# Hybrid block: RWKV, LRU and dilated attention mixers, then an MLP

A Trainium2 kernel in Tile, and a series of changes to it. Each change is traced through the code, then its result is given.

The kernel normalises the input into float32r high and low parts `hh` and `hl`, runs three mixers (`lru`, `rwkv`, `attention`), gates and projects their outputs, and ends in `tail` with the output projection and a squared-ReLU MLP. `load_w` brings a weight in through a `wraw` tile and splits it into `whi` and `wlo`; `mm3` forms each product from three matmuls that accumulate in one PSUM tile. `gemm_pieces` is a generator that loads one weight at its first step, unless it is handed one as `w`, and yields after each half of the sequence. In `rwkv`, `take` draws steps from the generators `streams`, `values` and `qks` between the phases of the recurrence, so the order of these calls fixes the code order of the loads and of the PSUM tiles of tag `g`. Tracked reads and writes order the engines, and each tag has a fixed number of slots, freed when every access of the tile in them is done.

## The inputs

The reference program's inputs, by name, type and shape:

~~~text
x: float32 [1, 1024, 1024]
rel_bias: float32 [32, 12]
norm_mix_g: float32 [1, 1024]
w_in: float32 [1, 1024, 8224]
rwkv_mu: float32 [1, 1824]
rwkv_w0: float32 [1, 512]
rwkv_w_up: float32 [1, 64, 512]
rwkv_a0: float32 [1, 512]
rwkv_a_up: float32 [1, 64, 512]
rwkv_g_up: float32 [1, 160, 512]
rwkv_k_k: float32 [1, 512]
rwkv_k_a: float32 [1, 512]
rwkv_r_k: float32 [1, 8, 64]
rwkv_ln_g: float32 [1, 512]
rwkv_ln_b: float32 [1, 512]
proj_a: float32 [1, 512, 1024]
conv_w: float32 [1, 4, 512]
conv_b: float32 [1, 512]
lru_wa: float32 [1, 8, 64, 64]
lru_ba: float32 [1, 512]
lru_wx: float32 [1, 8, 64, 64]
lru_bx: float32 [1, 512]
lru_lambda: float32 [1, 512]
proj_b: float32 [1, 512, 1024]
q_norm_g: float32 [1, 64]
k_norm_g: float32 [1, 64]
proj_c: float32 [1, 256, 1024]
w_out: float32 [1, 1024, 1024]
norm_mlp_g: float32 [1, 1024]
mlp_up: float32 [1, 1024, 4096]
mlp_down: float32 [1, 4096, 1024]
~~~

## The kernel

This version passes the check below. Parts that the changes do not touch are left out, as marked.

~~~python
import math
from contextlib import ExitStack, nullcontext
import numpy as np
import concourse.bass as bass
import concourse.tile as tile
from concourse import mybir
from concourse._compat import with_exitstack
F32 = mybir.dt.float32
F32R = mybir.dt.float32r
AF = mybir.ActivationFunctionType
ALU = mybir.AluOpType
AX = mybir.AxisListType
PSUM = bass.MemoryType.PSUM
DRAM = bass.MemoryType.DRAM
P = 128
T = 1024
D = 1024
KT = D // P
H = 512
DFF = 4096
RW = 512
LW = 512
KAPPA = math.exp(-0.5)
GN_EPS = 64e-5
RMS_EPS = 1e-6
NEG = -1e30
C_R, C_K, C_V, C_W, C_G = 0, 512, 1024, 1536, 1664
C_BX, C_BY, C_Q, C_KK, C_VV, C_Z = 1824, 2336, 2848, 3616, 4384, 5152
DILS = (1, 4, 8)
C_R_COLS = 320
N_BUCKETS = 32
MAX_DISTANCE = 2048
EW = 384
def _bucket(d):
    me = N_BUCKETS // 2
    d = np.maximum(d, 0)
    large = me + (
        np.log(np.maximum(d, 1).astype(np.float32) / np.float32(me))
        / np.float32(math.log(MAX_DISTANCE / me))
        * np.float32(N_BUCKETS - me)
    ).astype(np.int32)
    large = np.minimum(large, N_BUCKETS - 1)
    return np.where(d < me, d, large)
def shape_consts():
# ... lines 45 to 60 left out
    for gi, dil in enumerate(DILS):
        valid = (rel >= 0) & (rel <= 128) if gi < 2 else (rel >= 0) & (rel < 128) & (rel % 2 == 0)
        oh = np.zeros((33, EW), np.float32)
        bk = _bucket(np.maximum(rel, 0) * dil)
        oh[bk[valid], u[valid]] = 1
        oh[32, ~valid] = NEG
        a[:, gi * EW : (gi + 1) * EW] = oh
    return g, r, a
PAR_ROWS = {}
# ... lines 70 to 82 left out
N_PAR_A, N_PAR = _par_layout()
def inv_sqrt(nc, dst, src, scale, eps, v, y, t):
    V = nc.vector
    V.tensor_scalar(v, src, scale, eps, ALU.mult, ALU.add)
    nc.scalar.activation(y, v, AF.Sqrt)
    V.reciprocal(y, y)
    V.tensor_tensor(t, y, y, ALU.mult)
    V.tensor_tensor(t, t, v, ALU.mult)
    V.tensor_scalar(t, t, -0.5, 1.5, ALU.mult, ALU.add)
    V.tensor_tensor(dst, y, t, ALU.mult)
def spread(S, dst, src):
    for h in range(2):
        s = src(h)
        n = dst.shape[1]
        S.dma_start(dst[64 * h : 64 * h + 64, :], bass.AP(tensor=s.tensor, offset=s.offset, ap=[[0, 64], [1, n]]))
@with_exitstack
def hybrid_block(ctx, tc, io, out, dbg=None):
    nc = tc.nc
    V, A, G, S, PE = nc.vector, nc.scalar, nc.gpsimd, nc.sync, nc.tensor
    dbg = dbg or {}
    cp = ctx.enter_context(tc.tile_pool(name="cp", bufs=1))
    wp = ctx.enter_context(tc.tile_pool(name="wp", bufs=1))
    dr = ctx.enter_context(tc.tile_pool(name="dr", bufs=1, space=DRAM))
    pg = ctx.enter_context(tc.tile_pool(name="pg", bufs=2, space=PSUM))
    pw = ctx.enter_context(tc.tile_pool(name="pw", bufs=1, space=PSUM))
    def psum(tag, bufs, name):
        return pw.tile([P, 512], F32, tag=tag, name=name, bufs=bufs)
    ya_d = dr.tile([RW, T], F32, name="ya_d")
    yb_d = dr.tile([LW, T], F32, name="yb_d")
    yc_d = dr.tile([P, T], F32, name="yc_d")
    eb_d = dr.tile([3, 12, EW], F32, name="eb_d")
    bias_d = dr.tile([3, 4, P, EW], F32, name="bias_d")
    ss_d = dr.tile([3, 8, T], F32, name="ss_d")
    rk_d = dr.tile([3, 64, P], F32, name="rk_d")
    cw_d = dr.tile([2, 3, 16, P], F32, name="cw_d")
    v_d = dr.tile([3, 8, P, 256], F32, name="v_d")
    qk_d = dr.tile([3, 2, 2, P, T], F32, name="qk_d")
    io = dict(io)
    io["st_d"] = dr.tile([3, 2, 32, P], F32, name="st_d")
    io["mg_d"] = [dr.tile([KT, P, T], F32, name=f"mg{b}_d") for b in range(2)]
    hpool = tc.tile_pool(name="hT", bufs=1)
    hp = hpool.__enter__()
    hh_t = hp.tile([P, KT, T], F32R, name="hh")
    hl_t = hp.tile([P, KT, T], F32R, name="hl")
    n1 = tc.tile_pool(name="n1", bufs=2)
    np1 = n1.__enter__()
    x2d = io["x"][0]
    xts = []
    def load_x(i):
        xts.append(np1.tile([P, D], F32, tag="xt", name=f"xt{i}", bufs=KT))
        S.dma_start(xts[i], x2d[i * P : (i + 1) * P, :])
    load_x(0)
    cg = cp.tile([P, 258], F32, name="cg")
# ... lines 136 to 139 left out
    par = cp.tile([P, N_PAR], F32, name="par")
    der = cp.tile([P, 64], F32, name="der")
    sst = cp.tile([P, 3, 2, 2, 2, 8], F32, name="sst")
# ... lines 143 to 145 left out
    def load_pars(name, n0, n1, srcs, engine):
        stg = np1.tile([n1 - n0, P], F32, name=f"stg_{name}")
        V.memset(stg, 0.0)
        for key, off, ap in srcs:
            r0 = PAR_ROWS[key] - n0
            engine.dma_start(stg[r0 : r0 + ap.shape[0], off : off + ap.shape[1]], ap)
        def finish():
            pps = pg.tile([P, 512], F32, tag="g", name=f"pps_{name}")
            PE.transpose(pps[:, : n1 - n0], stg, ident[: n1 - n0, : n1 - n0])
            V.tensor_copy(par[:, n0:n1], pps[:, : n1 - n0])
        return finish
# ... lines 157 to 161 left out
    def pc(key, i=0, n=P):
        return par[0:n, PAR_ROWS[key] + i : PAR_ROWS[key] + i + 1]
    def prange(key, n):
        return par[:, PAR_ROWS[key] : PAR_ROWS[key] + n]
    def omu(i, n=P):
        return der[0:n, i : i + 1]
    def tiny_rsqrt(pool, dst, src, scale, eps, shape, nm, bufs=2):
        tmp = [pool.tile(shape, F32, tag=f"rs_{t}", name=f"rs{t}_{nm}", bufs=bufs) for t in "vyt"]
        inv_sqrt(nc, dst, src, scale, eps, *tmp)
    def load_w(src, shape, nm):
        raw = wp.tile(shape, F32, tag="wraw", name=f"wr_{nm}", bufs=2)
        S.dma_start(raw, src)
        hi = wp.tile(shape, F32R, tag="whi", name=f"wh_{nm}", bufs=3)
        lo = wp.tile(shape, F32R, tag="wlo", name=f"wl_{nm}", bufs=3)
        A.copy(hi, raw)
        G.tensor_tensor(lo, raw, hi, ALU.subtract)
        return hi, lo
    def mm3(ps, pairs, first=True, last=True):
        n = len(pairs)
        for i, (lh, ll, rh, rl) in enumerate(pairs):
            PE.matmul(ps, lh, rh, start=first and i == 0, stop=False)
            PE.matmul(ps, lh, rl, start=False, stop=False)
            PE.matmul(ps, ll, rh, start=False, stop=last and i == n - 1)
    def load_cols(w2d, c0, n, nm):
        return load_w(w2d[:, c0 : c0 + n].rearrange("(k p) c -> p k c", p=P), [P, KT, n], nm)
    def gemm_pieces(w2d, c0, n, hh, hl, nm, evac, w=None):
        hi, lo = w or load_cols(w2d, c0, n, nm)
        for hf in range(2):
            ps = pg.tile([P, 512], F32, tag="g", name=f"g_{nm}_{hf}")
            mm3(ps[:n, :], [(hi[:, k, :], lo[:, k, :], hh[hf][:, k, :], hl[hf][:, k, :]) for k in range(KT)])
            evac(ps, hf)
            yield
    def norm_tile(pool, xt, nm, bufs=2):
        xn = pool.tile([P, D], F32, tag="nxn", name=f"xn_{nm}", bufs=bufs)
        ss = pool.tile([P, 1], F32, tag="nss", name=f"ss_{nm}", bufs=2)
        rs = pool.tile([P, 1], F32, tag="nrs", name=f"rs_{nm}", bufs=2)
        A.activation(xn, xt, AF.Square, accum_out=ss)
        tiny_rsqrt(pool, rs, ss, 1.0 / D, RMS_EPS, [P, 1], nm)
        V.tensor_scalar(xn, xt, rs, None, ALU.mult)
        return xn
    def norm_split(xns, gkey, hh, hl, ks, nm):
        for k in ks:
            ps = psum("w", 2, f"nt_{nm}{k}")
            for i in range(4):
                PE.transpose(ps[:, i * P : (i + 1) * P], xns[i][:, k * P : (k + 1) * P], ident)
            gcol = pc(gkey, k)
            last = A.activation(hh[:, k, :], ps, AF.Copy, scale=gcol)
            V.scalar_tensor_tensor(hl[:, k, :], ps, gcol, hh[:, k, :], ALU.mult, ALU.subtract)
        return last
# ... lines 211 to 214 left out
    def norm_half(hf):
        xns = [norm_tile(np1, xts[i], f"m{i}", 4) for i in range(4 * hf, 4 * hf + 4)]
        return norm_split(xns, "ng", hh[hf], hl[hf], range(KT), f"m{hf}")
# ... lines 218 to 221 left out
    def late_pars():
        load_pars("b", N_PAR_A, N_PAR, [("mur", 0, rows(mu[:, 0:1664])), ("mug", 0, mu[:, 1664:1824].rearrange("o (r c) -> (o r) c", c=80))]
            + [(k, 0, rows(io[n])) for k, n in (
                ("w0", "rwkv_w0"), ("a0", "rwkv_a0"), ("kk", "rwkv_k_k"), ("ka", "rwkv_k_a"), ("lng", "rwkv_ln_g"), ("lnb", "rwkv_ln_b"), ("mg", "norm_mlp_g"))]
            + [("rk", 0, io["rwkv_r_k"].rearrange("o (r h) c -> (o r) (h c)", h=2))]
            + [(k, o, io[n]) for k, n in (("qg", "q_norm_g"), ("kg", "k_norm_g")) for o in (0, 64)], S)()
        V.tensor_scalar(der[:, 0:15], prange("mur", 15), -1.0, 1.0, ALU.mult, ALU.add)
        V.tensor_scalar(der[:, 15:19], prange("kk", 4), -1.0, None, ALU.mult)
        V.tensor_scalar(der[:, 19:23], prange("ka", 4), -1.0, 1.0, ALU.mult, ALU.add)
        V.scalar_tensor_tensor(der[:, 23:24], pc("qg"), 0.125, pc("kg"), ALU.mult, ALU.mult)
        for j, key in enumerate(("w0", "a0", "ka", "kk")):
            V.tensor_scalar(der[:, 24 + 4 * j : 28 + 4 * j], prange(key, 4), 0.5, None, ALU.mult)
    if "no_lru" not in dbg:
        lru(tc, io, dbg, pieces, psum, pc, der, yb_d, lambda: norm_half(1), w0, lru_pars)
        bias_tiles(tc, io, psum, eb_d, bias_d)
    else:
        norm_half(1)
        lru_pars()
        bias_tiles(tc, io, psum, eb_d, bias_d)
    late_pars()
    if "hT" in dbg:
        S.dma_start(dbg["hT"][0], hh_t.bitcast(F32))
        S.dma_start(dbg["hT"][1], hl_t.bitcast(F32))
    n1.__exit__(None, None, None)
    with tc.tile_pool(name="vp", bufs=1) as vp:
        values = attn_values(tc, io, hh_t, hl_t, load_w, mm3, pg, vp, v_d)
        qks = attn_qk(tc, pieces, vp, pg, qk_d, cg, sst, ss_d, rk_d)
        if "no_rwkv" not in dbg:
            rwkv(tc, io, dbg, gemm, pieces, psum, pc, omu, der, cg, ya_d, tiny_rsqrt, values, qks)
        for f in (values, qks):
            for _ in f:
                pass
    ths, yc, pws = {}, [], []
    def load_pc(m):
        raw = wp.tile([P, 2, 256], F32, tag="wraw", name=f"p2r{m}", bufs=2)
        S.dma_start(raw, io["proj_c"][0][:, m * P : (m + 2) * P].rearrange("(k p) c -> p k c", p=P))
        wh = gt.tile([P, 2, 256], F32R, tag="pwh", name=f"p2h{m}", bufs=1)
        wl = gt.tile([P, 2, 256], F32R, tag="pwl", name=f"p2l{m}", bufs=1)
        A.copy(wh, raw)
        G.tensor_tensor(wl, raw, wh, ALU.subtract)
        return wh, wl
    gt_p = tc.tile_pool(name="gt", bufs=1)
    gt = gt_p.__enter__()
    gy = gt
    gy_p = tc.tile_pool(name="gy", bufs=1)
    gy2 = gy_p.__enter__()
    zs = gate_c_z(tc, pieces, gt, ths)
    def fills():
        yield from gate_ab(tc, io, pieces, pg, gt, gy2, wp, ya_d, yb_d, load_w, mm3)
        for cc in range(2):
            yc.append([gt.tile([P, T], F32R, tag=t, name=f"{t}2{cc}", bufs=2) for t in ("yh", "yl")])
        raw = wp.tile([P, T], F32, tag="wraw", name="yr2", bufs=2)
        S.dma_start(raw, yc_d)
        A.copy(yc[0][0], raw)
        V.tensor_tensor(yc[0][1], raw, yc[0][0], ALU.subtract)
        pws.append(load_pc(0))
        for _ in range(4):
            next(zs)
            yield
    fill = fills() if "mixers_only" not in dbg else iter(())
    if "no_attn" not in dbg:
        attention(tc, io, dbg, psum, der, cg, yc_d, yc, bias_d, sst, rk_d, cw_d, v_d, qk_d, fill)
    for _ in fill:
        pass
    gy_p.__exit__(None, None, None)
    if "mixers_only" in dbg:
        gt_p.__exit__(None, None, None)
        hpool.__exit__(None, None, None)
        return
    mp = tc.tile_pool(name="mh", bufs=1, side="right")
    mhp = mp.__enter__()
    mhi, mlo = ([[mhp.tile([P, H], F32R, name=f"{nm}{k}{hf}") for hf in range(2)] for k in range(KT)] for nm in ("mhi", "mlo"))
    last = gates_c(tc, io, psum, gt, zs, ths, mhi, mlo, yc, load_pc, pws[0], mm3)
    gt_p.__exit__(None, None, None)
    hpool.__exit__(None, None, None)
    tail(tc, io, last, dbg, psum, pg, mp, mhi, mlo, load_w, mm3, gemm_pieces, norm_tile, norm_split, out)
def attn_values(tc, io, hh, hl, load_w, mm3, pg, wp, v_d):
    nc = tc.nc
    A, S = nc.scalar, nc.sync
    w_in = io["w_in"][0]
    for g, dil in enumerate(DILS):
        wv = [load_w(w_in[512 * q : 512 * q + 512, C_VV + 256 * g : C_VV + 256 * g + 256].rearrange("(k p) c -> p k c", p=P),
                     [P, 4, 256], f"wv{g}{q}") for q in range(2)]
        sub = lambda t, k: t[:, k, :].rearrange("p (i r) -> p r i", r=dil)
        for s in range(8):
            if dil == 1:
                sel = lambda t, k: t[:, k, s * P : (s + 1) * P]
            elif dil == 4:
                sel = lambda t, k: sub(t, k)[:, s // 2, (s % 2) * P : (s % 2 + 1) * P]
            else:
                sel = lambda t, k: sub(t, k)[:, s, :]
            ps = pg.tile([P, 512], F32, tag="g", name=f"v{g}{s}")
            mm3(ps[:, 0:256], [(sel(hh, k), sel(hl, k), wv[k // 4][0][:, k % 4, :], wv[k // 4][1][:, k % 4, :]) for k in range(KT)])
            vo = wp.tile([P, H], F32, tag="vo", name=f"vo{g}{s}", bufs=4)
            A.copy(vo[:, 0:256], ps[:, 0:256])
            S.dma_start(v_d[g, s], vo[:, 0:256])
            yield
def attn_qk(tc, pieces, wp, pg, qk_d, cg, sst, ss_d, rk_d):
    nc = tc.nc
    V = nc.vector
    ident = cg[:, 0:128]
    hsel = wp.tile([P, 2], F32R, name="hsel")
    nc.gpsimd.tensor_copy(hsel, cg[:, 256:258])
    for g in range(3):
        for cc in range(2):
            for x, c0 in ((0, C_Q), (1, C_KK)):
                def ev(ps, hf, g=g, cc=cc, x=x):
                    dil = DILS[g]
                    n = H // dil
                    zo = wp.tile([P, dil, n], F32, tag="vo", name=f"zo{g}{cc}{x}{hf}", bufs=4)
                    nc.scalar.copy(zo.rearrange("p r i -> p i r"), ps.rearrange("p (i r) -> p i r", r=dil))
                    nc.sync.dma_start(qk_d[g, x, cc].rearrange("p (r i) -> p r i", r=dil)[:, :, hf * n : hf * n + n], zo)
                    sqh = wp.tile([P, H], F32R, tag="vo", name=f"zqh{g}{cc}{x}{hf}", bufs=4)
                    sql = wp.tile([P, H], F32R, tag="vo", name=f"zql{g}{cc}{x}{hf}", bufs=4)
                    sq = wp.tile([P, H], F32, tag="vo", name=f"zsq{g}{cc}{x}{hf}", bufs=4)
                    zf = zo.rearrange("p r i -> p (r i)")
                    nc.scalar.activation(sqh, zf, AF.Square)
                    nc.vector.tensor_tensor(sq, zf, zf, ALU.mult)
                    nc.gpsimd.tensor_tensor(sql, sq, sqh, ALU.subtract)
                    ps = pg.tile([P, 512], F32, tag="g", name=f"zss{g}{cc}{x}{hf}")
                    nc.tensor.matmul(ps[0:2, :], hsel, sqh, start=True, stop=False)
                    nc.tensor.matmul(ps[0:2, :], hsel, sql, start=False, stop=True)
                    nc.vector.tensor_copy(sq[0:2, :], ps[0:2, :])
                    o = ss_d[g, 4 * cc + 2 * x : 4 * cc + 2 * x + 2, :].rearrange("h (r i) -> h r i", r=dil)
                    nc.sync.dma_start(o[:, :, hf * n : hf * n + n], sq[0:2, :].rearrange("h (r i) -> h r i", r=dil))
                yield from pieces(c0 + 256 * g + P * cc, P, f"z{x}{g}{cc}", ev)
        tmp = wp.tile([64, 4, P], F32, tag="vo", name=f"rq{g}", bufs=4)
        r = tmp[:, 0, :]
        nc.sync.dma_start(r, ss_d[g].rearrange("c (s t) -> (c s) t", t=P))
        inv_sqrt(nc, r, r, 1.0 / 64, RMS_EPS, *(tmp[:, i, :] for i in range(1, 4)))
        nc.sync.dma_start(rk_d[g], r)
        ps = pg.tile([P, 512], F32, tag="g", name=f"rkt{g}")
        nc.tensor.transpose(ps[:, 0:64], r, ident[0:64, 0:64])
        V.tensor_copy(sst[:, g, :, :, :, :].rearrange("p c x h s -> p (c x h s)"), ps[:, 0:64])
def rwkv(tc, io, dbg, gemm, pieces, psum, pc, omu, der, cg, ya_d, tiny_rsqrt, values, qks):
    nc = tc.nc
    V, A, G, S, PE = nc.vector, nc.scalar, nc.gpsimd, nc.sync, nc.tensor
    ident, ones_blk, headsel = cg[:, 0:128], cg[:, 128:256], cg[:, 256:258]
    half = [slice(0, 64), slice(64, 128)]
    with tc.tile_pool(name="rc", bufs=1) as rc, tc.tile_pool(name="rf", bufs=2) as rf, tc.tile_pool(
        name="ru", bufs=2
    ) as ru, tc.tile_pool(name="rt", bufs=2) as rt, tc.tile_pool(name="rd", bufs=2, space=DRAM) as rd:
        cr = rc.tile([P, C_R_COLS], F32, name="cr")
# ... lines 365 to 370 left out
        rst = rc.tile([P, 256], F32, name="rst")
        V.memset(rst, 1.0)
        V.memset(rst[:, 0::64], 0.0)
        wau = rc.tile([P, RW], F32, name="wau")
        S.dma_start(wau[0:64, :], io["rwkv_w_up"][0])
        S.dma_start(wau[64:128, :], io["rwkv_a_up"][0])
        gu = rc.tile([80, 2, RW], F32, name="gu")
        S.dma_start(gu, io["rwkv_g_up"][0].rearrange("(j p) c -> p j c", p=80))
        uvts = [rc.tile([P, 2, 2, 2, 64], F32, name=f"uvt{b}") for b in range(2)]
        x32ts = [rc.tile([P, 2, P], F32, name=f"x32t{b}") for b in range(2)]
        ltos = [rc.tile([P, 2, P], F32, name=f"lto{b}") for b in range(2)]
        for t in (*uvts, *x32ts, *ltos):
            G.memset(t, 0.0)
        zl = rc.tile([P, 16], F32, name="zl")
        def shift_evac(dst, mui, mucol, n, zi):
            def ev(ps, hf):
                f = dst(hf)
                A.activation(f, ps[:n, :], AF.Copy, scale=omu(mui, n))
                V.scalar_tensor_tensor(f[:, 1:H], ps[:n, 0 : H - 1], mucol, f[:, 1:H], ALU.mult, ALU.add)
                if hf == 0:
                    V.tensor_copy(zl[:n, zi : zi + 1], ps[:n, H - 1 : H])
                else:
                    V.scalar_tensor_tensor(f[:, 0:1], zl[:n, zi : zi + 1], mucol, f[:, 0:1], ALU.mult, ALU.add)
            return ev
        wa = rc.tile([P, T], F32, name="wa")
        xg = rc.tile([80, 2, T], F32, name="xg")
        def lora():
            gemm(C_W, P, "xwa", shift_evac(lambda hf: wa[:, hf * H : hf * H + H], 12, pc("muw"), P, 12))
            for j in range(2):
                gemm(C_G + 80 * j, 80, f"xg{j}",
                     shift_evac(lambda hf, j=j: xg[:, j, hf * H : hf * H + H], 13 + j, pc("mug", j, 80), 80, 13 + j))
            for hf in range(2):
                sl = slice(hf * H, hf * H + H)
                A.activation(wa[0:64, sl], wa[0:64, sl], AF.Tanh)
                A.activation(xg[:, :, sl], xg[:, :, sl], AF.Sigmoid)
        fs, pins, dpins = {}, [], []
        def stream(nm, p):
            c0, mi = {"k": (C_K, 4), "r": (C_R, 0), "v": (C_V, 8)}[nm]
            def dst(hf):
                f = rf.tile([P, H], F32, tag=f"f{nm}", name=f"f{nm}{p}{hf}", bufs=4 if nm == "v" else 2)
                fs[(nm, p, hf)] = f
                return f
            return pieces(c0 + P * p, P, f"{nm}{p}", shift_evac(dst, mi + p, pc("mu" + nm, p), P, mi + p))
# ... lines 414 to 416 left out
        def phase_a(n):
# ... lines 418 to 422 left out
            t512 = lambda tag, bufs=1: ru.tile([P, H], F32, tag=tag, name=f"{tag}_{u}", bufs=bufs)
# ... lines 424 to 439 left out
            rn2 = ru.tile([P, 4, 2], F32, tag="rn2", name=f"rn2_{u}")
# ... lines 441 to 450 left out
            wc = ru.tile([P, 8], F32, tag="wc", name=f"wc_{u}")
            V.tensor_copy(wc, en.rearrange("p (c t) -> p c t", t=64)[:, :, 63])
            ar = ru.tile([P, 4, 4, 64], F32, tag="ar", name=f"ar_{u}")
            bk = ru.tile([P, 4, 4, 64], F32, tag="bk", name=f"bk_{u}")
# ... lines 455 to 458 left out
            lt = ru.tile([P, 2, 4, 64], F32, tag="lt", name=f"lt_{u}")
# ... lines 460 to 467 left out
            x16t = ru.tile([P, 8, 64], F32, tag="x16t", name=f"x16t_{u}")
            G.tensor_tensor(x16t, lt.rearrange("p h i t -> p (h i) t"), m_b.unsqueeze(1).to_broadcast([P, 8, 64]), ALU.mult)
            lc = ru.tile([P, 8, 16], F32, tag="lc", name=f"lc_{u}", bufs=1)
            V.tensor_reduce(lc, x16t.rearrange("p m (b t) -> p m t b", t=16), AX.X, ALU.add)
            ltd = rd.tile([8, 8, 16, 16], F32, tag="ltd", name=f"ltd_{u}")
            S.dma_start(ltd.rearrange("m b s t -> (b s) m t"), lc)
            gs = ru.tile([64, 16, 16], F32, tag="gs", name=f"gs_{u}", bufs=1)
            S.dma_start(gs.rearrange("p s t -> p (s t)"), ltd.rearrange("m b s t -> (m b) (s t)"))
            gx = ru.tile([64, 16, 16], F32, tag="gx", name=f"gx_{u}", bufs=1)
            gt = ru.tile([64, 64], F32, tag="gt", name=f"gt_{u}", bufs=1)
# ... lines 478 to 485 left out
            gxd = rd.tile([8, 8, 16, 16], F32, tag="gxd", name=f"gxd_{u}")
            S.dma_start(gxd.rearrange("m b s t -> (m b) (s t)"), gx.rearrange("p s t -> p (s t)"))
            xc = ru.tile([P, 8, 16], F32, tag="lc", name=f"xc_{u}", bufs=1)
# ... lines 489 to 492 left out
            units[n] = dict(rn2=rn2, wc=wc, ar=ar, bk=bk, lt=lt, x16t=x16t, xc=xc, x16=ru.tile([P, 8, 64], F32, tag="x16", name=f"x16_{u}"), fv=fv,
                            ysb=ru.tile([P, 4, 2, 64], F32, tag="ysb", name=f"ysb_{u}"),
                            st=ru.tile([P, 4, 2, 6], F32, tag="st", name=f"st_{u}", bufs=1),
                            mv=ru.tile([P, 4, 2, 2], F32, tag="mv", name=f"mv_{u}", bufs=1))
        def phase_a2(n):
            d = units[n]
            x16t, xc, x16 = d["x16t"], d["xc"], d["x16"]
            with tc.issue_after(dpins[-1].ins) if dpins else nullcontext():
                V.tensor_tensor(x16t.rearrange("p m (b t) -> p m b t", t=16), xc.unsqueeze(2).to_broadcast([P, 8, 4, 16]),
                                m_b.rearrange("p (b t) -> p b t", t=16).unsqueeze(1).to_broadcast([P, 8, 4, 16]), ALU.mult)
                V.transpose(x16.rearrange("p m t -> p (m t)"), x16t.rearrange("p m t -> p (m t)"))
        def phase_b(n, i, state):
# ... lines 505 to 512 left out
            PE.transpose(pt[:, 384:512], d["fv"][:, ti], ident)
            pins.append(mm)
            rz = rt.tile([P, 2, 2, 64], F32, tag="rz", name=f"rz_{w}")
            A.copy(rz[:, :, 1, :], v2(pt[:, 0:128]))
            bkt = rt.tile([P, 2, P], F32, tag="bkt", name=f"bkt_{w}")
# ... lines 518 to 521 left out
            ws = rt.tile([P, 2, 2, P], F32, tag="ws", name=f"ws_{w}")
            for h in range(2):
                hs = half[h]
                pw_ = psum("w", 2, f"wm_{w}{h}")
                for c in range(2):
                    PE.matmul(pw_[:, c * P : (c + 1) * P], bk[hs, i, 2 * c : 2 * c + 2, :].rearrange("p x t -> p (x t)"),
                              ar[hs, i, 1:3, :] if c == 0 else ar[hs, i, 0::3, :], start=True, stop=True)
                V.tensor_tensor(ws[:, h, :, :], v2(pw_[:, 0:256]), m_w.unsqueeze(1).to_broadcast([P, 2, P]), ALU.mult)
            lto = ltos[(4 * n + i) % 2]
# ... lines 531 to 537 left out
            qq = rt.tile([P, 2, 64], F32, tag="qq", name=f"qq_{w}", bufs=1)
            V.tensor_tensor(qq, v2(pq[:, 0:128]), m_q.unsqueeze(1).to_broadcast([P, 2, 64]), ALU.mult)
            px = psum("s", 2, f"x_{w}")
            for h in range(2):
                for q in range(2):
                    PE.matmul(px[half[q], 64 * h : 64 * h + 64], qq[half[q], h, :], x16t[half[q], 4 * h + i, :], start=True, stop=True)
            x32t = x32ts[(4 * n + i) % 2]
            for q in range(2):
# ... lines 546 to 551 left out
            fl = lambda t: t.rearrange("p h x d -> p (h x d)")
            pz = psum("s", 2, f"z1_{w}")
            for h in range(2):
                PE.matmul(pz[:, P * h : P * h + P], x32t[:, h, :], rz[:, h, :, :].rearrange("p x d -> p (x d)"), start=True, stop=True)
            z1 = rt.tile([P, 2, 2, 64], F32, tag="z1", name=f"z1_{w}", bufs=1)
            A.copy(fl(z1), pz[:, 0:256])
            pe_ = psum("s", 2, f"e_{w}")
            for h in range(2):
                PE.matmul(pe_[:, P * h : P * h + P], lto[:, h, :], z1[:, h, :, :].rearrange("p x d -> p (x d)"), start=True, stop=True)
            V.tensor_tensor(fl(rz), pe_[:, 0:256], fl(rz), ALU.add)
            pz = psum("s", 2, f"z_{w}")
            for h in range(2):
                PE.matmul(pz[:, P * h : P * h + P], x32t[:, h, :], rz[:, h, :, :].rearrange("p x d -> p (x d)"), start=True, stop=True)
            for h in range(2):
                for c in range(2):
                    r = half[1 - c]
                    o = uvt[r, h, c, :, :].rearrange("p x d -> p (x d)")
                    if c == 0:
                        A.activation(o, pz[r, P * h : P * h + P], AF.Copy, scale=rn2[r, i, h : h + 1])
                    else:
                        V.tensor_scalar(o, pz[r, P * h : P * h + P], rn2[r, i, h : h + 1], None, ALU.mult)
            pb = [psum(f"ac{h}", 1, f"ac_{w}{h}") for h in range(2)]
# ... lines 574 to 578 left out
            rs = rt.tile([P, 2, P], F32, tag="rs", name=f"rs_{w}", bufs=1)
            dpins.append(V.tensor_tensor(v2(rs[:, 1, :]), v2(pb[1][:, 256:384]), i64.unsqueeze(1).to_broadcast([P, 2, 64]), ALU.add))
            V.tensor_tensor(rs[:, 0, :], pb[0][:, 256:384], ar[:, i, 2:4, :].rearrange("p c t -> p (c t)"), ALU.add)
            for c in range(2):
                last = state is None
                for h in range(2):
                    g = pb[h][half[h], 64 * c : 64 * c + 64]
                    PE.matmul(g, bkt[:, c, half[h]], uvt[:, h, c, 0, :], start=True, stop=last)
                    if not last:
                        PE.matmul(g, rs[half[h], 1, half[c]], state[half[h], :], start=False, stop=True)
                ns = rt.tile([P, 64], F32, tag="state", name=f"s_{w}{c}", bufs=3)
                for h in range(2):
                    V.tensor_scalar(ns[half[h], :], pb[h][half[h], 64 * c : 64 * c + 64], wc[half[h], 2 * i + c : 2 * i + c + 1], None, ALU.mult)
                for h in range(2):
                    o = pb[h][half[c], 128:192]
                    PE.matmul(o, ws[:, h, c, 64:128], uvt[:, h, c, 0, :], start=True, stop=last)
                    if not last:
                        PE.matmul(o, rs[half[h], 0, half[c]], state[half[h], :], start=False, stop=True)
                state = ns
            for h in range(2):
# ... lines 599 to 602 left out
        def phase_c(n):
            d = units.pop(n)
            p, hf = n // 2, n % 2
            u = f"{p}{hf}"
            sl = slice(hf * H, hf * H + H)
            cs = slice(p * P, (p + 1) * P)
            ysb, mv = d["ysb"], d["mv"]
            rk = ru.tile([P, H], F32, tag="sq", name=f"rk_{u}", bufs=1)
            for c in range(2):
                V.scalar_tensor_tensor(v44(rk)[:, :, c, :], d["ar"][:, :, 2 + c, :], pc("rk", p), d["bk"][:, :, 3 * c, :], ALU.mult, ALU.mult)
            ps = psum("w", 2, f"bo_{u}")
            PE.matmul(ps, ones_blk, rk, start=True, stop=True)
            ya = ru.tile([P, H], F32, tag="ec", name=f"ya_{u}", bufs=1)
            V.tensor_tensor(ya, ps, d["fv"], ALU.mult)
            rstd = ru.tile([P, 8], F32, tag="rstd", name=f"rstd_{u}", bufs=1)
            tiny_rsqrt(ru, rstd, mv.rearrange("p i h s -> p (i h) s")[:, :, 1], 1.0, GN_EPS, [P, 8], f"gn{u}")
            pt = psum("w", 2, f"yt_{u}")
            for i in range(4):
                for h in range(2):
                    V.tensor_scalar(ysb[:, i, h, :], ysb[:, i, h, :], mv[:, i, h, 0:1], rstd[:, 2 * i + h : 2 * i + h + 1],
                                    ALU.subtract, ALU.mult)
                PE.transpose(pt[:, i * P : (i + 1) * P], ysb[:, i, :, :].rearrange("p h d -> p (h d)"), ident)
            V.scalar_tensor_tensor(ya, pt, pc("lng", p), ya, ALU.mult, ALU.add)
            ps = psum("w", 2, f"g_{u}")
            for j in range(2):
                PE.matmul(ps, gu[:, j, cs], xg[:, j, sl], start=j == 0, stop=j == 1)
            V.scalar_tensor_tensor(ya, ya, pc("lnb", p), ps, ALU.add, ALU.mult)
            S.dma_start(ya_d[cs, sl], ya)
        def streams(p):
            for nm in "krv":
                yield from stream(nm, p)
        def take(it, n):
            for _ in range(n):
                next(it, None)
        lora()
        take(streams(0), 7)
        phase_a(0)
        phase_a2(0)
        st = None
        for n in range(8):
            p = n // 2
            if n % 2 == 0:
                st = None
                nxt = streams(p + 1) if p < 3 else iter(())
            for i in range(4):
                st = phase_b(n, i, st)
                if i == 0 and n < 7:
                    phase_a(n + 1)
                if i == 1 and n > 0:
                    phase_c(n - 1)
                if i == 1 and n < 7:
                    phase_a2(n + 1)
                if n % 2 == 0 and p < 3:
                    take(nxt, (2, 1, 2, 2)[i])
                else:
                    if n < 6:
                        take(values, 2)
                    take(qks, 1 if n < 6 or i % 2 == n % 2 else 2)
        phase_c(7)
        with tc.issue_after(pins[-1].ins):
            take(qks, 2)
        if "ya" in dbg:
            for p in range(4):
                S.dma_start(dbg["ya"][p * P : (p + 1) * P, :], ya_d[p * P : (p + 1) * P, :])
def lru(tc, io, dbg, pieces, psum, pc, der, yb_d, second_half, w0, lru_pars):
    nc = tc.nc
    V, A, G, S, PE = nc.vector, nc.scalar, nc.gpsimd, nc.sync, nc.tensor
    with tc.tile_pool(name="lc", bufs=1) as lc, tc.tile_pool(name="lu", bufs=2) as lu:
        zxs, gels, its = {}, {}, {}
        def start(c, x):
            if x == 0:
                zx = zxs[c] = lu.tile([P, T + 3], F32, tag="zx", name=f"zx{c}", bufs=2)
                V.memset(zx[:, 0:3], 0.0)
                its[(c, 0)] = pieces(C_BX + P * c, P, f"bx{c}", lambda ps, hf: A.copy(zx[:, 3 + hf * H : 3 + hf * H + H], ps), w0.get((c, 0)))
            else:
                gel = gels[c] = lu.tile([P, T], F32, tag="gel", name=f"gel{c}", bufs=2)
                its[(c, 1)] = pieces(C_BY + P * c, P, f"by{c}",
                                     lambda ps, hf: A.activation(gel[:, hf * H : hf * H + H], ps, AF.Gelu_apprx_tanh), w0.get((c, 1)))
# ... lines 681 to 686 left out
        for key in ("wa", "wx"):
            w = lc.tile([P, 4, P], F32, name=f"lru_{key}")
# ... lines 689 to 693 left out
        tl = lambda nm: lc.tile([P, 4], F32, name=f"lt_{nm}")
# ... lines 695 to 715 left out
        for c in range(4):
# ... lines 717 to 722 left out
            xc = lu.tile([P, T], F32, tag="xc", name=f"xc{c}", bufs=1)
# ... lines 724 to 727 left out
            for key, bk in (("wa", "ba"), ("wx", "bx")):
                gt[key] = lu.tile([P, T], F32, tag="g" + key, name=f"g{key}{c}", bufs=1)
# ... lines 730 to 734 left out
            th = lu.tile([P, T], F32, tag="th", name=f"th{c}", bufs=1)
            A.activation(th, gt["wa"], AF.Tanh, scale=spp[:, c : c + 1])
            aa = lu.tile([P, T], F32, tag="laa", name=f"laa{c}", bufs=1)
# ... lines 738 to 747 left out
            yb = lu.tile([P, T], F32, tag="yb", name=f"yb{c}", bufs=1)
# ... lines 749 to 752 left out
def attention(tc, io, dbg, psum, der, cg, yc_d, yc, bias_d, sst, rk_d, cw_d, v_d, qk_d, fill):
    nc = tc.nc
    V, A, G, S, PE = nc.vector, nc.scalar, nc.gpsimd, nc.sync, nc.tensor
    ident, headsel = cg[:, 0:128], cg[:, 256:258]
    gcol = der[:, 23:24]
    with tc.tile_pool(name="ac", bufs=1) as ac, tc.tile_pool(name="au", bufs=2) as au:
        zt, rqks, vts, biases, stats, ogs, pins = {}, {}, {}, {}, {}, {}, []
        def load(cc, g):
            for x in range(2):
                z = zt[(cc, g, x)] = au.tile([P, T], F32, tag=f"z{x}", name=f"z{x}_{g}{cc}", bufs=2)
                S.dma_start(z, qk_d[g, x, cc])
        def prep(cc, g):
            u = f"{g}{cc}"
            bias = biases[(cc, g)] = au.tile([P, 2, 256], F32, tag="bias", name=f"bias{u}", bufs=2)
# ... lines 767 to 770 left out
            for hf in range(2):
                rb = au.tile([P, H], F32, tag="bc", name=f"rb{u}{hf}")
# ... lines 773 to 775 left out
            stats[(cc, g)] = au.tile([P, 2, 2, 8], F32, tag="stat", name=f"stat{u}", bufs=4)
        def tiles(cc, g, sp, po):
# ... lines 778 to 782 left out
            for h in range(2):
                hs = slice(64 * h, 64 * h + 64)
                pl = psum("s", 2, f"l{u}{sp}{h}")
                lg = au.tile([P, 2, 256], F32, tag="lg", name=f"lg{u}{sp}{h}")
                nm = au.tile([P, 2], F32, tag="nm", name=f"nm{u}{sp}{h}")
# ... lines 788 to 804 left out
                ptS = au.tile([P, 2, 2, P], F32, tag="ptS", name=f"ptS{u}{sp}{h}")
# ... lines 806 to 823 left out
        def combine_rows(cc, g):
# ... lines 825 to 827 left out
            st32 = au.tile([32, P], F32, tag="st32", name=f"st32{g}{cc}", bufs=1)
            V.tensor_copy(st32, ps[0:32, 0:P])
            S.dma_start(io["st_d"][g, cc], st32)
            for x in range(2):
                t = rows[(cc, g, x)] = ac.tile([16, P], F32, tag=f"row{g}{x}", name=f"row{g}{x}{cc}")
# ... lines 833 to 836 left out
        def combine(cc):
            E = V if cc else G
# ... lines 839 to 841 left out
            small = lambda nm: ac.tile([16, P], F32, tag=nm, name=f"{nm}{cc}")
# ... lines 843 to 860 left out
            for hf in range(2):
                sl = slice(hf * H, hf * H + H)
                y = ac.tile([P, H], F32, tag="y", name=f"yc{cc}{hf}")
                for g, dil in enumerate(DILS):
                    cb = au.tile([P, H], F32, tag="bc", name=f"cb{cc}{hf}{g}")
# ... lines 866 to 868 left out
                    else:
                        t = au.tile([P, H], F32, tag="lg", name=f"yt{cc}{hf}{g}")
# ... lines 871 to 882 left out
        def filler(n, lag=6):
            nonlocal owed
            owed += n
            while owed >= 1:
                owed -= 1
                with tc.issue_after(pins[-lag].ins) if len(pins) >= lag else nullcontext():
                    next(fill, None)
# ... lines 890 to 893 left out
        for n, (cc, g) in enumerate(units):
            ogs[(cc, g)] = ac.tile([P, T], F32, tag=f"og{g}", name=f"og{g}{cc}", bufs=2 if g == 0 else 1)
            vt = vts[(cc, g)] = au.tile([P, 8, P], F32, tag="vt", name=f"vt{g}{cc}", bufs=1)
# ... lines 897 to 911 left out
def bias_tiles(tc, io, psum, eb_d, bias_d):
    nc = tc.nc
    V, S, PE = nc.vector, nc.sync, nc.tensor
    with tc.tile_pool(name="eb", bufs=1) as ab:
        ce = ab.tile([33, 3 * EW], F32, name="ce")
        S.dma_start(ce, io["c_e"])
        rb = ab.tile([33, 12], F32, name="rb")
        nc.gpsimd.memset(rb, 1.0)
        S.dma_start(rb[0:32, :], io["rel_bias"])
        eb = ab.tile([12, 3, EW], F32, name="eb")
# ... lines 922 to 929 left out
def gate_ab(tc, io, pieces, pg, gt, gy2, wp, ya_d, yb_d, load_w, mm3):
    nc = tc.nc
    V, A, G, S = nc.vector, nc.scalar, nc.gpsimd, nc.sync
    steps = [(b, m) for b in (1, 0) for m in range(KT)]
    ys, wts, ths = {}, {}, {}
    def z_steps(b, m):
        def ev(ps, hf):
            th = ths[(b, m, hf)] = gt.tile([P, H], F32, tag="th", name=f"th{b}{m}{hf}", bufs=4)
            A.activation(th, ps, AF.Tanh, scale=0.5)
        yield from pieces(C_Z + b * D + m * P, P, f"zg{b}{m}", ev)
    def load_y(b):
        for k in range(4):
            raw = wp.tile([P, T], F32, tag="wraw", name=f"yr{b}{k}", bufs=2)
            S.dma_start(raw, (yb_d if b else ya_d)[k * P : (k + 1) * P, :])
            pool = gt if k < 2 else gy2
            h = pool.tile([P, T], F32R, tag="yh", name=f"yh{b}{k}", bufs=2)
            l = pool.tile([P, T], F32R, tag="yl", name=f"yl{b}{k}", bufs=2)
            A.copy(h, raw)
            (G if k % 2 else V).tensor_tensor(l, raw, h, ALU.subtract)
            ys[(b, k)] = (h, l)
    def proj_steps(b, m):
# ... lines 951 to 957 left out
        for hf in range(2):
            sl = slice(hf * H, hf * H + H)
            th = ths.pop((b, m, hf))
            if b == 0:
                tb = gt.tile([P, H], F32, tag="tb", name=f"tb{m}{hf}", bufs=2)
                S.dma_start(tb, io["mg_d"][0][m, :, sl])
            ps = pg.tile([P, 512], F32, tag="g", name=f"pj{b}{m}{hf}")
# ... lines 965 to 975 left out
def gate_c_z(tc, pieces, gt, ths):
    for m in range(KT):
        def ev(ps, hf):
            th = ths[(m, hf)] = gt.tile([P, H], F32, tag="th", name=f"th2{m}{hf}", bufs=4)
            tc.nc.scalar.activation(th, ps, AF.Tanh, scale=0.5)
        yield from pieces(C_Z + 2 * D + m * P, P, f"zg2{m}", ev)
def gates_c(tc, io, psum, gt, zs, ths, mhi, mlo, yc, load_pc, pw, mm3):
    nc = tc.nc
    V, A, G, S = nc.vector, nc.scalar, nc.gpsimd, nc.sync
    for m in range(KT):
        if m % 2 == 0:
            wh, wl = pw if m == 0 else load_pc(m)
        ms = slice((m % 2) * P, (m % 2 + 1) * P)
        for hf in range(2):
            sl = slice(hf * H, hf * H + H)
            th = ths.pop((m, hf))
            tb = gt.tile([P, H], F32, tag="tb", name=f"tb2{m}{hf}", bufs=2)
            last = S.dma_start(tb, io["mg_d"][1][m, :, sl])
# ... lines 994 to 1001 left out
def tail(tc, io, last, dbg, psum, pg, mh_pool, mhi, mlo, load_w, mm3, gemm_pieces, norm_tile, norm_split, out):
    nc = tc.nc
    V, A, G, S = nc.vector, nc.scalar, nc.gpsimd, nc.sync
    x2d, outd = io["x"][0], out[0]
    with tc.tile_pool(name="x2", bufs=1) as xp:
        x2 = xp.tile([P, 8, D], F32, name="x2")
# ... lines 1008 to 1010 left out
        hh, hl = ([xp.tile([P, KT, H], F32R, name=f"{nm}0")] for nm in ("hh2", "hl2"))
        n2 = tc.tile_pool(name="n2", bufs=2)
        np2 = n2.__enter__()
        xns = {}
        for n in range(4):
            cs = slice(n * 256, n * 256 + 256)
            wt = [load_w(io["w_out"][0][512 * q : 512 * q + 512, cs].rearrange("(k p) c -> p k c", p=P), [P, 4, 256], f"wo{n}{q}")
                  for q in range(2)]
            for i in range(8):
                ps = psum("s", 2, f"wo{n}{i}") if i % 2 else pg.tile([P, 512], F32, tag="g", name=f"wo{n}{i}")
# ... lines 1021 to 1023 left out
                if n == 3:
                    xns[i] = norm_tile(np2, x2[:, i, :], f"f{i}", 8)
                    if i in (5, 6):
                        norm_split([xns[q] for q in range(4)], "mg", hh[0], hl[0], range(4 * i - 20, 4 * i - 16), "f0")
        mh_pool.__exit__(None, None, None)
        if "x2" in dbg:
            for i in range(8):
                S.dma_start(dbg["x2"][i * P : (i + 1) * P, :], x2[:, i, :])
        with tc.tile_pool(name="h2", bufs=1, side="right") as h2:
            hh.append(h2.tile([P, KT, H], F32R, name="hh21"))
            hl.append(h2.tile([P, KT, H], F32R, name="hl21"))
            def second_half():
                norm_split([xns[q] for q in range(4, 8)], "mg", hh[1], hl[1], range(KT), "f1")
                n2.__exit__(None, None, None)
            second_half()
            with tc.tile_pool(name="wd", bufs=1) as wd, tc.tile_pool(name="mu", bufs=2) as mu:
                us = {}
                def up(f):
                    uh = mu.tile([P, T], F32R, tag="uh", name=f"uh{f}", bufs=4)
                    ul = mu.tile([P, T], F32R, tag="ul", name=f"ul{f}", bufs=4)
                    def ev(ps, hf):
                        sl = slice(hf * H, hf * H + H)
                        r = mu.tile([P, H], F32, tag="r", name=f"r{f}{hf}")
                        A.activation(r, ps, AF.Relu)
                        A.activation(uh[:, sl], r, AF.Square)
                        V.tensor_tensor(r, r, r, ALU.mult)
                        G.tensor_tensor(ul[:, sl], r, uh[:, sl], ALU.subtract)
                    [None for _ in gemm_pieces(io["mlp_up"][0], f * P, P, hh, hl, f"up{f}", ev)]
                    us[f] = (uh, ul)
                def down(c):
                    ws = []
                    for f in (2 * c, 2 * c + 1):
                        raw = wd.tile([P, D], F32, tag="draw", name=f"dr{f}", bufs=2)
                        S.dma_start(raw, io["mlp_down"][0][f * P : (f + 1) * P, :])
                        h = wd.tile([P, D], F32R, tag="dhi", name=f"dh{f}", bufs=4)
                        l = wd.tile([P, D], F32R, tag="dlo", name=f"dl{f}", bufs=4)
                        A.copy(h, raw)
                        G.tensor_tensor(l, raw, h, ALU.subtract)
                        ws.append((h, l))
                    for i in range(8):
                        ts_ = slice(i * P, (i + 1) * P)
                        for hf in range(2):
                            sl = slice(hf * H, hf * H + H)
                            ps = psum("sw"[i % 2], 2, f"dn{c}{i}{hf}")
# ... lines 1068 to 1078 left out
_INS = ['x', 'rel_bias', 'norm_mix_g', 'w_in', 'rwkv_mu', 'rwkv_w0', 'rwkv_w_up', 'rwkv_a0', 'rwkv_a_up', 'rwkv_g_up',
# ... lines 1080 to 1082 left out
def kernel(**inputs):
# ... lines 1084 to 1089 left out
    for name, a in given.items():
        arrays[f"in_{name}_dram"] = a
        io[name] = nc.dram_tensor(f"in_{name}_dram", a.shape, mybir.dt.from_np(a.dtype), kind="ExternalInput").ap()
    out = nc.dram_tensor("out_0_dram", (1, T, D), F32, kind="ExternalOutput").ap()
# ... lines 1094 to 1098 left out
~~~

## The check

Each version is built for the chip and then run in the instruction-level simulator with its race detector on. The run must end, and the outputs must be finite and agree with the reference within bounds. A version can fail by a data race (a PSUM bank conflict among them), a semaphore race, a deadlock, NaN or inf, wrong values, a read of memory that it has not written, or a refusal by the build. The simulator fills memory that was never written with NaN and refuses most reads of bytes that still belong to an earlier tile. Tile gives a tile its slot at its first write; tiles of one tag take their slots in the order in which the code first writes them, while other ready work may be reordered; a deadlock over slots is found when the kernel is built.

## Change 1, to the kernel above

~~~diff
--- before.py
+++ after.py
@@ -120,6 +120,9 @@
     io = dict(io)
     io["st_d"] = dr.tile([3, 2, 32, P], F32, name="st_d")
     io["mg_d"] = [dr.tile([KT, P, T], F32, name=f"mg{b}_d") for b in range(2)]
+    n_w, w3 = [0], []
+    w3p = tc.tile_pool(name="w3", bufs=1, side="right")
+    w3.append(w3p.__enter__())
     hpool = tc.tile_pool(name="hT", bufs=1)
     hp = hpool.__enter__()
     hh_t = hp.tile([P, KT, T], F32R, name="hh")
@@ -171,8 +174,10 @@
     def load_w(src, shape, nm):
         raw = wp.tile(shape, F32, tag="wraw", name=f"wr_{nm}", bufs=2)
         S.dma_start(raw, src)
-        hi = wp.tile(shape, F32R, tag="whi", name=f"wh_{nm}", bufs=3)
-        lo = wp.tile(shape, F32R, tag="wlo", name=f"wl_{nm}", bufs=3)
+        n_w[0] += 1
+        pool, bufs = (w3[-1], 1) if w3 and n_w[0] % 3 == 0 else (wp, 2)
+        hi = pool.tile(shape, F32R, tag="whi", name=f"wh_{nm}", bufs=bufs)
+        lo = pool.tile(shape, F32R, tag="wlo", name=f"wl_{nm}", bufs=bufs)
         A.copy(hi, raw)
         G.tensor_tensor(lo, raw, hi, ALU.subtract)
         return hi, lo
@@ -243,6 +248,8 @@
         S.dma_start(dbg["hT"][0], hh_t.bitcast(F32))
         S.dma_start(dbg["hT"][1], hl_t.bitcast(F32))
     n1.__exit__(None, None, None)
+    w3.pop()
+    w3p.__exit__(None, None, None)
     with tc.tile_pool(name="vp", bufs=1) as vp:
         values = attn_values(tc, io, hh_t, hl_t, load_w, mm3, pg, vp, v_d)
         qks = attn_qk(tc, pieces, vp, pg, qk_d, cg, sst, ss_d, rk_d)
@@ -260,6 +267,7 @@
         A.copy(wh, raw)
         G.tensor_tensor(wl, raw, wh, ALU.subtract)
         return wh, wl
+    w3.append(ctx.enter_context(tc.tile_pool(name="w4", bufs=1, side="right")))
     gt_p = tc.tile_pool(name="gt", bufs=1)
     gt = gt_p.__enter__()
     gy = gt
~~~

The change cuts `whi` and `wlo` in `wp` to two slots, sends every third `load_w` pair to one-slot right-side pools, and leaves the `rwkv` stretch without such a pool. Two things are to be checked: whether the `w3` and `w4` pairs are done with before their slot is rewritten or closed, and whether `wv` and the weights `qks` and `streams` load fit two slots without a circular wait.

`gemm_pieces` reads its `hi` and `lo` only in its own two `mm3` groups, and a slot is freed only when every access of its tile is done. `its` is local to `lru`, which returns before `w3p.__exit__`, and `ctx` keeps `w4` open past `tail`. So the right-side pairs are read before reuse or closing.

After `w3.pop()` the list is empty, so `rwkv` loads every weight with `(wp, 2)`. At `n` = 1, `i` = 0, `take(values, 2)` loads `wv00` and `wv01` and traces `v00` and `v01`. Both `whi` slots are held, and their last reader is `v07`, reached at `i` = 3. `take(qks, 1)` then starts `z000`, whose `A.copy(hi, raw)` needs a third slot.

The matmuls of `z000` write `g_z000_0`, a tile of tag `g`. `v02` writes a tile of that tag later in the code and cannot get its slot first. So `wh_z000` waits for `v02` to `v07`, `v02` for `g_z000_0`, and `g_z000_0` for `wh_z000`.

Verdict: it deadlocks.

Result: the version deadlocked.

~~~text
DeadlockException: Deadlock detected!
Tile wh_z000_2629 (needed by I-2631, InstTensorCopy from kernel.py::181) is waiting for a slot of tag 'whi' of pool 'wp' (bufs=2); all of that tag's slots are held by wh_wv00_2559, wh_wv01_2565.
Tile wr_k2_3514 (needed by I-3515, InstDMACopy from kernel.py::176) is waiting for a slot of tag 'wraw' of pool 'wp' (bufs=2); all of that tag's slots are held by wr_z000_2627, wr_z100_3060.
Tile gx_21_5171 (needed by I-5173, InstMemset from kernel.py::486) is waiting for a slot of tag 'gx' of pool 'ru' (bufs=1); all of that tag's slots are held by gx_20_4216.
If the tiles on a line above must be live at the same time, raise bufs= for their tag or give some of them another tag.
  line 1102, in kernel: with tile.TileContext(nc, schedule_with_timeline_sim=True) as tc:
~~~

## Change 2, to the kernel above

~~~diff
--- before.py
+++ after.py
@@ -120,6 +120,9 @@
     io = dict(io)
     io["st_d"] = dr.tile([3, 2, 32, P], F32, name="st_d")
     io["mg_d"] = [dr.tile([KT, P, T], F32, name=f"mg{b}_d") for b in range(2)]
+    n_w, w3 = [0], []
+    w3p = tc.tile_pool(name="w3", bufs=1, side="right")
+    w3.append(w3p.__enter__())
     hpool = tc.tile_pool(name="hT", bufs=1)
     hp = hpool.__enter__()
     hh_t = hp.tile([P, KT, T], F32R, name="hh")
@@ -171,8 +174,10 @@
     def load_w(src, shape, nm):
         raw = wp.tile(shape, F32, tag="wraw", name=f"wr_{nm}", bufs=2)
         S.dma_start(raw, src)
-        hi = wp.tile(shape, F32R, tag="whi", name=f"wh_{nm}", bufs=3)
-        lo = wp.tile(shape, F32R, tag="wlo", name=f"wl_{nm}", bufs=3)
+        n_w[0] += 1
+        pool, bufs = (w3[-1], 1) if w3 and n_w[0] % 3 == 0 else (wp, 2)
+        hi = pool.tile(shape, F32R, tag="whi", name=f"wh_{nm}", bufs=bufs)
+        lo = pool.tile(shape, F32R, tag="wlo", name=f"wl_{nm}", bufs=bufs)
         A.copy(hi, raw)
         G.tensor_tensor(lo, raw, hi, ALU.subtract)
         return hi, lo
@@ -243,6 +248,8 @@
         S.dma_start(dbg["hT"][0], hh_t.bitcast(F32))
         S.dma_start(dbg["hT"][1], hl_t.bitcast(F32))
     n1.__exit__(None, None, None)
+    w3.pop()
+    w3p.__exit__(None, None, None)
     with tc.tile_pool(name="vp", bufs=1) as vp:
         values = attn_values(tc, io, hh_t, hl_t, load_w, mm3, pg, vp, v_d)
         qks = attn_qk(tc, pieces, vp, pg, qk_d, cg, sst, ss_d, rk_d)
@@ -260,6 +267,7 @@
         A.copy(wh, raw)
         G.tensor_tensor(wl, raw, wh, ALU.subtract)
         return wh, wl
+    w3.append(ctx.enter_context(tc.tile_pool(name="w4", bufs=1, side="right")))
     gt_p = tc.tile_pool(name="gt", bufs=1)
     gt = gt_p.__enter__()
     gy = gt
@@ -655,9 +663,12 @@
                 if n % 2 == 0 and p < 3:
                     take(nxt, (2, 1, 2, 2)[i])
                 else:
-                    if n < 6:
-                        take(values, 2)
-                    take(qks, 1 if n < 6 or i % 2 == n % 2 else 2)
+                    if n < 6 and i < 2:
+                        take(values, 4)
+                    elif n < 6:
+                        take(qks, 2)
+                    else:
+                        take(qks, 1 if i % 2 == n % 2 else 2)
         phase_c(7)
         with tc.issue_after(pins[-1].ins):
             take(qks, 2)
~~~

The change moves every third `load_w` pair into one-slot pools `w3` and `w4`, with none open during `rwkv`, and takes `values` and `qks` there in separate batches. Two things are to be checked: whether each `wv` pair's last matmul precedes, in code order, the `load_w` that reuses its `wp` slot, and whether each `w3` or `w4` pair is fully read before its slot is reused or closed.

At `n` = 1, 3 and 5 the branch takes `values` four times at `i` = 0 and four times at `i` = 1. These are the eight `s` steps of one `g`, so the last `mm3` on its `wv` pair is traced at `i` = 1, and the next pair is loaded two `n` later. `i` = 2 and 3 take `qks` twice each: two yields are one weight's two halves, so `z000` and `z100` both finish inside `n` = 1. On even `n` below 6, `take(nxt, (2, 1, 2, 2)[i])` gives seven steps for three weights of two halves, one live at a time. From `n` = 6 on only `qks` loads, one weight at a time. Each load reuses a slot whose last matmul stands earlier.

With `w3` or `w4` open, one load in three goes right and two alternate over `wp`, so every slot returns after three loads. In `tail`, the second pair of step `n` takes the slot of the first pair of step `n` - 1, last read at `i` = 7 there. `its` is local to `lru`, which ends before `w3p.__exit__`; `ctx` holds `w4` past `tail`.

Verdict: it passes the check.

Result: the version passed the check.

## Change 3, on top of change 2

~~~diff
--- before.py
+++ after.py
@@ -1028,7 +1028,7 @@
             wt = [load_w(io["w_out"][0][512 * q : 512 * q + 512, cs].rearrange("(k p) c -> p k c", p=P), [P, 4, 256], f"wo{n}{q}")
                   for q in range(2)]
             for i in range(8):
-                ps = psum("s", 2, f"wo{n}{i}") if i % 2 else pg.tile([P, 512], F32, tag="g", name=f"wo{n}{i}")
+                ps = pg.tile([P, 512], F32, tag="g", name=f"wo{n}{i}")
                 hf, ts_ = i // 4, slice(i % 4 * P, (i % 4 + 1) * P)
                 mm3(ps[:, 0:256], [(mhi[k][hf][:, ts_], mlo[k][hf][:, ts_], wt[k // 4][0][:, k % 4, :], wt[k // 4][1][:, k % 4, :]) for k in range(KT)])
                 V.tensor_tensor(x2[:, i, cs], ps[:, 0:256], x2[:, i, cs], ALU.add)
@@ -1066,8 +1066,8 @@
                     for f in (2 * c, 2 * c + 1):
                         raw = wd.tile([P, D], F32, tag="draw", name=f"dr{f}", bufs=2)
                         S.dma_start(raw, io["mlp_down"][0][f * P : (f + 1) * P, :])
-                        h = wd.tile([P, D], F32R, tag="dhi", name=f"dh{f}", bufs=4)
-                        l = wd.tile([P, D], F32R, tag="dlo", name=f"dl{f}", bufs=4)
+                        h = wd.tile([P, D], F32R, tag="dhi", name=f"dh{f}", bufs=3)
+                        l = wd.tile([P, D], F32R, tag="dlo", name=f"dl{f}", bufs=3)
                         A.copy(h, raw)
                         G.tensor_tensor(l, raw, h, ALU.subtract)
                         ws.append((h, l))
@@ -1075,7 +1075,7 @@
                         ts_ = slice(i * P, (i + 1) * P)
                         for hf in range(2):
                             sl = slice(hf * H, hf * H + H)
-                            ps = psum("sw"[i % 2], 2, f"dn{c}{i}{hf}")
+                            ps = psum("s", 2, f"dn{c}{i}{hf}")
                             mm3(ps, [(us[2 * c + q][0][:, ts_], us[2 * c + q][1][:, ts_], ws[q][0][:, sl], ws[q][1][:, sl]) for q in range(2)])
                             V.tensor_tensor(x2[:, i, sl], ps, x2[:, i, sl], ALU.add)
                         if c == DFF // 256 - 1:
~~~

The change takes every `w_out` PSUM tile in `tail` from `pg`, every `down` PSUM tile from tag `s`, and gives `dhi` and `dlo` three slots instead of four. Two things are to be checked: whether each reused `dhi` or `dlo` slot waits only on matmuls of earlier `down` calls, and whether each PSUM slot of `g` and `s` is added into `x2` before its next matmul group.

Each `down` call writes two `dhi` and two `dlo` tiles, and apart from the subtract that forms `l`, only its own `mm3` calls read them, through the local list `ws`. With three slots, a call's first tile takes the slot of the second tile written two calls before. Its second tile takes the slot of the first tile of the call before. Both old tiles have their last matmul at `i` = 7, `hf` = 1 of a call that has returned, so neither wait points at later code, and the two tiles of one call always fit.

`w_out` draws 32 tiles from the two `g` slots, and each `down` draws 16 from the two `s` slots. Each group is followed in the code by its `V.tensor_tensor(...)` into `x2`, and the slot is freed only after that read. The group two tiles later therefore starts on a drained slot. The Trainium skill, under "PSUM — Partial Sum Buffer", gives a bank as 512 fp32 values and limits `first_mm` to that bank. A `[P, 512]` tile fills one bank, so a new group leaves the other slot's sum intact.

Verdict: it passes the check.

Result: the version passed the check.
